# A change to a kernel

A Trainium2 kernel in raw Bass. Each change is traced through the code before it is run; then its result is given, and at the end why.

## The inputs

From the reference program:

~~~python
D_MODEL = 1024
BATCH = 1
SEQ = 256
DEPTH = 2
CHUNK = 64
N_MIXERS = 2
HEAD_SIZE = 64
N_HEADS = D_MODEL // HEAD_SIZE
D_FF = 4 * D_MODEL
CONV_WIDTH = 3
D_DECAY_LORA = 64
D_AAA_LORA = 64
D_MV_LORA = 32
D_GATE_LORA = 160
N_CONV_LAYERS = (DEPTH + 1) // 2
N_RWKV_LAYERS = DEPTH // 2
N_VRES = max(N_RWKV_LAYERS - 1, 0)
N_MOD = 6
NORM_EPS = 1e-6
GN_EPS = 64e-5
Q_BLOCK = 128
HEAD_DIM = 64
A_HEADS = D_MODEL // HEAD_DIM
A_KV_HEADS = 4
IDX_HEADS = 8
IDX_DIM = 64
TOPK_MAX = 256
B_HEADS = D_MODEL // HEAD_DIM
D_FF_2 = 4 * D_MODEL
ROPE_THETA = 10000.0
EPS = 1e-6
N_A = DEPTH // 2
N_B = DEPTH - N_A
A_Q = A_HEADS * HEAD_DIM
A_KV = A_KV_HEADS * HEAD_DIM
A_QI = IDX_HEADS * IDX_DIM
A_IN = A_Q + 2 * A_KV + A_QI + IDX_DIM + IDX_HEADS
A_SPLITS = [A_Q, A_Q + A_KV, A_Q + 2 * A_KV, A_Q + 2 * A_KV + A_QI, A_Q + 2 * A_KV + A_QI + IDX_DIM]
B_QK = B_HEADS * HEAD_DIM
B_KV_IN = 2 * B_QK + B_HEADS
_drawn_inputs = setup_inputs
def setup_inputs(seed=0):
    out = dict(first_inputs(seed))
    for name, value in second_inputs(seed + 1).items():
        if name != "x":
            out[name + "_2"] = value
    return out
def setup_inputs(seed=0):
    import zlib
    import numpy as np
    out = dict(_drawn_inputs(seed))
    spreads = {}
    factors = {'rw_w1': 6.603,
     'rw_w2': 5.769,
     'rw_a0': 2.797,
     'rw_a1': 3.127,
     'rw_a2': 2.884,
     'rw_ln_w': 2.964,
     'rw_ln_b': 4.306,
     'g_kv_2': 29.45,
     'g_attn_b_2': 28.976,
     'g_mlp_2': 4.816,
     'g_final_2': 30.468}
    for name, (base, spread) in spreads.items():
        noise = np.random.default_rng([zlib.crc32(name.encode()), seed]).standard_normal(out[name].shape)
        drawn = base * np.exp(spread * noise) if base else spread * noise
        out[name] = __import__('jax').numpy.asarray(drawn.astype(out[name].dtype))
    for name, factor in factors.items():
        out[name] = (out[name] * factor).astype(out[name].dtype)
    return out
~~~

## The kernel

This version passes the check below. Parts that the changes do not touch are left out, as marked.

~~~python
import itertools
from contextlib import ExitStack
import concourse.bass as bass
import numpy as np
from concourse import mybir
ALU = mybir.AluOpType
ACT = mybir.ActivationFunctionType
F32 = mybir.dt.float32
F32R = mybir.dt.float32r
AX_X = mybir.AxisListType.X
P = 128
SEQ = 256
D = 1024
KT = D // P
QT = SEQ // P
FF = 4 * D
GROUPS = FF // D
# ... lines 18 to 23 left out
UC = 256
UPD = D // UC
# ... lines 26 to 30 left out
NORM_EPS = 1e-6
# ... lines 32 to 85 left out
def build(nc, A, out):
    with ExitStack() as ctx:
        sems = {}
        def sem(name):
            if name not in sems:
                sems[name] = ctx.enter_context(nc.semaphore(name))
            return sems[name]
# ... lines 93 to 102 left out
        FM = [P, KT, SEQ]
# ... lines 104 to 109 left out
        stage_wide, w_hi_wide, w_lo_wide = ([as_wide(m) for m in ms] for ms in (stage, w_hi, w_lo))
# ... lines 111 to 114 left out
        z_hi, z_lo = (at(n, FM, o, F32R) for n, o in zip(("z_hi", "z_lo"), act_off[2:]))
# ... lines 116 to 128 left out
        small = new("small", [P, 64])
        norm_st = new("norm_st", [P, 16])
        ss_half = norm_st[:, 0:4].rearrange("p (a n) -> p a n", a=QT)
        ss_all, ms_half, ss_log, root, root_sq, rms = (norm_st[:, 4 + 2 * i:6 + 2 * i] for i in range(6))
# ... lines 133 to 145 left out
        QUERY = (slice(0, P), slice(P, PACK))
        HALF = D // 2
        xs_sq = at("xs_sq", [P, QT, D], sq_off)
        xs_rw = at("xs_rw", [P, QT, 2, D], act_off[2])[:, :, 0, :]
        junk_start, junk_later = at("junk_start", [P, 2, HALF], scr_off), at("junk_later", [P, 2, HALF], act_off[1])
        gated = at("gated", [P, 2, HALF], act_off[1] + 4096)
        junk_x, junk_f = at("junk_x", [P, 2, HALF], tmp_off), at("junk_f", [P, 2, HALF], r_off[1])
        gated_f = at("gated_f", [P, 2, HALF], tmp_off + 4096)
        gate_rows = [at(f"gate_row{i}", [P, D], o) for i, o in enumerate((sq_off + 4096, scr_off + 20 * 1024, sq_off + 4096, r_off[0]))]
        final_row, out_row = at("final_row", [P, D], r_off[0] + 4096), at("out_row", [P, D], r_off[0])
        vec_in = at("vec_in", [P, 3, P], scr_off + 8192)
        ada_off = act_off + [tmp_off] + r_off[0:3] + [r_off[4] + 1024]
        ada_buf = [at(f"ada_buf{i}", [P, 2, D], o) for i, o in enumerate(ada_off)]
        ada_row = [at(f"ada_row{i}", [P, 2 * P], r_off[5] + 4096 + 1024 * i) for i in range(2)]
# ... lines 160 to 165 stand in the diff
        conv_y = at("conv_y", [P, 2, SEQ], scr_off + 8320)
        zf = [at(f"zf{i}", [P, 2, SEQ], scr_off + 12 * 1024 + 2048 * i) for i in range(2)]
        relu_b = [at(f"relu{i}", [P, 2, SEQ], scr_off + 16 * 1024 + 2048 * i) for i in range(2)]
        up_sum = [at(f"up_sum{i}", [P, 2, SEQ], scr_off + 16 * 1024 + 2048 * i) for i in range(2)]
# ... lines 170 to 172 left out
        lora_w2 = at("lora_w2", [P, D], scr_off + 9216)
        lora_a2 = lora_w2
        lora_g2a = at("lora_g2a", [P, D], scr_off + 14336)
# ... lines 176 to 241 left out
        out_tok = at("out_tok", [P, QT, D], scr_off)
        assert top[0] <= nc.sbuf_usable_end, (top[0], nc.sbuf_usable_end)
        acc = [ctx.enter_context(nc.psum_tensor(f"acc{i}", [P, 2, SEQ], F32)) for i in range(4)]
        un_pair = ctx.enter_context(nc.psum_tensor("un", [P, 2, 2, SEQ], F32))
        side_pair = ctx.enter_context(nc.psum_tensor("side", [P, 2, 2, SEQ], F32))
        un = [un_pair[:, i, :, :] for i in range(2)]
# ... lines 248 to 261 left out
        def flat(b):
            return b[:, :, :].rearrange("p a s -> p (a s)")
# ... lines 264 to 271 left out
        def add_dense(w, n):
            first = len(units)
# ... lines 274 to 277 left out
        def add_wide(w, r0=0, order=((0, 0), (0, 1), (1, 0), (1, 1))):
            first = len(units)
# ... lines 280 to 284 left out
        def add_mlp(w1, w2):
            first = len(units)
# ... lines 287 to 293 left out
        U_CONV_OUT = add_wide(A["conv_w_out"][0])
        U_MLP = [add_mlp(A["mlp_w1"][0], A["mlp_w2"][0])]
# ... lines 296 to 298 left out
        U_RWO = add_wide(A["rw_w_o"][0], 0, BY_ROWS)
# ... lines 300 to 302 left out
        U_KI = add([(0, KI_COLS, cols(w_in_a, A_KI, KI_COLS)[0][2]), (KI_COLS, P, cols(w_in_a, A_QI, P - KI_COLS)[0][2])])
# ... lines 304 to 310 left out
        U_OA = add_wide(A["w_o_a_2"][0], 0, BY_ROWS)
        U_MLP.append(add_mlp(A["w_up_2"][0], A["w_down_2"][0]))
        U_F = add([(0, HEADS, cols(w_kv, 2 * D, HEADS)[0][2]), (HEADS, 32, cols(w_kv, 0, 32 - HEADS)[0][2])])
# ... lines 314 to 317 left out
        U_OB = add_wide(A["w_o_b_2"][0], 0, BY_ROWS)
# ... lines 319 to 322 left out
        NU = len(units)
        LAST = (U_CONV_OUT, U_MLP[0] + 28, U_RWO, U_MLP[1] + 28, U_OA, U_MLP[2] + 28, U_OB, U_MLP[3] + 28)
# ... lines 325 to 332 left out
        V_MLP = [13]
        V_RKV = V_MLP[0] + 16
        V_MLP.append(V_RKV + 12)
        V_A = V_MLP[1] + 16
# ... lines 337 to 343 left out
        N_CONV, N_MLP0, N_RW, N_MLP1, N_FIN1, N_A, N_MLP2, N_B, N_MLP3, N_OUT = range(10)
# ... lines 345 to 352 left out
        hi_made, lo_made, unit_done, un_free = (sem(n) for n in ("hi_made", "lo_made", "unit_done", "un_free"))
        VEC_DMAS = 2
        def freed(v):
            return v + 1
        TURNED = (N_CONV, N_MLP0, N_RW, N_MLP1, N_A, N_MLP2, N_B, N_MLP3)
        def xs_of(n):
            return xs_rw if n == N_RW else xs_sq
        def sq_base(n):
            return 4 * (n if n < N_A else n - 1)
        def x_done(n):
            return 4 * (n if n < N_A else n - 1)
        def pieces(n):
            by_half = [(0, 0), (1, 0), (0, 1), (1, 1)]
            return sorted(by_half) if n == N_CONV else by_half
        def sums_of(n):
            return N_FIN1 if n == N_A else n
        def x_piece(m, a, n):
            return m[:, a, HALF * n:HALF * (n + 1)]
# ... lines 371 to 437 left out
        HEAD = (slice(0, HD), slice(HD, P))
        def pair_banks(p):
            return (acc[0], acc[1]) if p < PAIRS_BESIDE else (un[0], un[1])
        four_banks = (acc[3], acc[2], acc[3], un[0])
        def two_pairs(b, at_=0):
            return flat(b)[:, at_:at_ + P].rearrange("p (q s) -> p q s", q=2)
        def half_bank(b, at_):
            return flat(b)[:, 2 * P * at_:2 * P * (at_ + 1)].rearrange("p (c q) -> p c q", c=CHUNKS)
        block = ctx.enter_context(nc.Block())
        ada_first_landed = [sem(f"ada_first_landed{i}") for i in range(ADA_FIRST)]
        ada_landed = [sem(f"ada_landed{i}") for i in range(ADA_RING)]
# ... lines 449 to 454 stand in the diff
                if u >= NSTAGE:
                    sp.wait_ge(lo_made, 2 * (u - NSTAGE + 1))
                for lo, hi, src in units[u]:
                    sp.dma_start(stage_wide[u % NSTAGE] if u in wide else stage[u % NSTAGE][:, :, lo:hi], src).then_inc(landed[u % NSTAGE], 32 // len(units[u]))
            def load_piece(k):
                i = ADA_LOADS.index(k)
                if i >= ADA_ONCE + ADA_RING:
                    last = ADA_LOADS[i - ADA_RING]
                    if is_weighed(last):
                        sp.wait_ge(ada_weighed, 2 * ada_read(last))
                    else:
                        sp.wait_ge(ada_used, ada_read(last))
                sp.dma_start(ada_buf[ada_slot(k)][:], ada_src(k)).then_inc(ada_landed[ada_slot(k) - ADA_ONCE], 16)
            def row_of(vec):
                return A["vec_table"][vec:vec + KT].rearrange("t q -> (t q)").unsqueeze(0).to_broadcast([P, D])
            for k in range(ADA_FIRST):
                sp.dma_start(ada_buf[ada_slot(k)][:], ada_src(k)).then_inc(ada_first_landed[k], 16)
                if k == 0:
                    sp.dma_start(vec_in[:, 0:2, :], A["vec_table"][0:2 * P].rearrange("(t r) q -> r t q", r=P)).then_inc(vec_loaded, 16)
                    sp.dma_start(vec_in[0:N_VEC - 2 * P, 2, :], A["vec_table"][2 * P:]).then_inc(vec_loaded, 16)
                    sp.dma_start(const[0][:], A["const_table"][:, CONST_AT[0]:CONST_AT[1]]).then_inc(const_in, 16)
                if k == 1:
                    sp.dma_start(x[:], A["x"][0].rearrange("(a p) d -> p a d", p=P)).then_inc(x_loaded, 16)
            for u in range(NU):
                if u == U_MLP[0] + 8:
                    sp.dma_start(const[1][:], A["const_table"][:, CONST_AT[1]:CONST_AT[2]]).then_inc(sem("const_mid_in"), 16)
                    sp.wait_ge(sem("x_ready"), x_done(N_MLP0))
                    for (lo, hi, _), name in zip(LORA_COLS, ("rw_w1", "rw_a1", "rw_g1")):
                        sp.dma_start(lora1[:, :, lo:hi], A[name][0].rearrange("(t p) n -> p t n", p=P)).then_inc(sem("lora1_loaded"), 16)
                if u == U_RWK + NSTAGE:
                    sp.wait_ge(sem("x_ready"), x_done(N_RW))
                    sp.dma_start(lora_w2[0:RD, :], A["rw_w2"][0]).then_inc(lora_loaded, 16)
                    sp.dma_start(lora_w2[RD:RD + RA, :], A["rw_a2"][0]).then_inc(lora_loaded, 16)
                    sp.dma_start(lora_g2a[:, :], A["rw_g2"][0, 0:P, :]).then_inc(lora_loaded, 16)
                    last_g2 = A["rw_g2"][0, P:RG, :].rearrange("r (g i c) -> g r i c", g=4, c=P)
                    for g in range(4):
                        sp.dma_start(lora_g2b[32 * g:32 * g + 32, :, :], last_g2[g]).then_inc(lora_loaded, 16)
                if u == U_MLP[1] + UPD:
                    sp.wait_ge(sem("x_ready"), x_done(N_MLP1))
                    sp.dma_start(const[2][:], A["const_table"][:, CONST_AT[2]:]).then_inc(const_b_in, 16)
                    sp.dma_start(final_row[:], row_of(VEC_FINAL)).then_inc(sem("final_row_in"), 16)
                if u == U_MLP[3] + UPD:
                    sp.wait_ge(sem("x_ready"), x_done(N_MLP3))
                    sp.dma_start(out_row[:], row_of(VEC_GFIN)).then_inc(sem("out_row_in"), 16)
                if u == U_F:
                    sp.wait_ge(sem("x_ready"), x_done(N_MLP2))
                    sp.dma_start(b_f[:], A["b_f_2"].unsqueeze(0).to_broadcast([P // HEADS, HEADS])).then_inc(bf_loaded, 16)
                load_unit(u)
                if u == NSTAGE - 1:
                    for k in ADA_LOADS[ADA_FIRST:ADA_FIRST + ADA_RING]:
# ... lines 505 to 519 stand in the diff
        zf_ready, z_hi_made, z_lo_made, relu_ready = (sem(n) for n in ("zf_ready", "z_hi_made", "z_lo_made", "relu_ready"))
        lora1_scaled, lora1_done, lora1_out, lora1_turned, lora2_done, lora2_out = (
            sem(n) for n in ("lora1_scaled", "lora1_done", "lora1_out", "lora1_turned", "lora2_done", "lora2_out"))
        xx_ready, mix_ready, mix_hi, mix_lo = (sem(n) for n in ("xx_ready", "mix_ready", "mix_hi", "mix_lo"))
        ka_mixed, kk0_ready, kksq_ready, ss_done, ss_ready, ss_root = (sem(n) for n in ("ka_mixed", "kk0_ready", "kksq_ready", "ss_done", "ss_ready", "ss_root"))
# ... lines 525 to 542 left out
        def _(pool):
            G = nc.gpsimd
            chain = sem("pool_chain")
            count = [0]
            def link(ins):
                count[0] += 1
                ins.then_inc(chain, 1)
                pool.wait_ge(chain, count[0])
            pool.wait_ge(sem("lora1_loaded"), 16 * 3)
            pool.wait_ge(ada_summed, len(WEIGHED_SETS))
            for lo, hi, which in LORA_COLS:
                mu = vecT[:, VEC_MU + 8 * which:VEC_MU + 8 * which + 8].unsqueeze(2).to_broadcast([P, KT, hi - lo])
                G.tensor_tensor(lora1_mu[:, :, lo:hi], lora1[:, :, lo:hi], mu, ALU.mult).then_inc(lora1_scaled, 1)
            for m in range(KT):
                pool.wait_ge(mix_hi, m + 1)
                G.tensor_tensor(h_lo[:, m, :], mixf[:, m % 4, :], h_hi[:, m, :].bitcast(F32), ALU.subtract).then_inc(mix_lo, 1)
            pool.wait_ge(sem("rw_ready"), 1)
            pool.wait_ge(un_free, freed(V_RKV + 7))
# ... lines 561 to 631 left out
            for r in range(N_ROPE):
                n = 1 if r == ROPE_KI else 2
                pool.wait_ge(un_free, freed(V_A + ROPE_USE[r]))
                if r:
                    pool.wait_ge(sem("rope_done"), r)
                G.tensor_tensor(rope_c[:, 0:n, :], rope_in[r % 2][:, 0:n, :], cos_root.unsqueeze(1).to_broadcast([P, n, SEQ]), ALU.mult)\
                    .then_inc(sem("cos_done"), 1)
                if r in (ROPE_Q, ROPE_Q + 1):
                    u = U_QA + 2 + r - ROPE_Q
                    pool.wait_ge(lo_made, 2 * u)
                    for s in range(2):
                        pool.wait_ge(hi_made, 2 * u + s + 1)
                        G.tensor_tensor(w_lo[u % 2][:, W_HALF[s], :], stage[u % NSTAGE][:, W_HALF[s], :], w_hi[u % 2][:, W_HALF[s], :].bitcast(F32),
                                        ALU.subtract).then_inc(lo_made, 1)
            pool.wait_ge(sem("cumk_ready"), 8)
            for p in range(PAIRS):
                if p >= 2:
                    pool.wait_ge(logits_read, PAIRS + p - 1)
                for qt in range(QT):
# ... lines 651 to 656 stand in the diff
            def split_half(u, s):
                if u >= NU:
                    return
                n = unit_cols(u)
                if s == 0:
                    act.wait_ge(landed[u % NSTAGE], 32 * (u // NSTAGE + 1))
                    if u >= 2:
                        act.wait_ge(unit_done, u - 1)
                half = W_HALF[s]
                if u == U_F:
                    A_(four_of(w_hi[u % 2], half), four_times(stage[u % NSTAGE], half), ACT.Copy).then_inc(hi_made, 1)
                    return
                A_(w_hi[u % 2][:, half, 0:n], stage[u % NSTAGE][:, half, 0:n], ACT.Copy).then_inc(hi_made, 1)
            def split(u):
                split_half(u, 0)
                split_half(u, 1)
            chain = sem("act_chain")
            count = [0]
            def link(ins):
                count[0] += 1
                ins.then_inc(chain, 1)
                act.wait_ge(chain, count[0])
# ... lines 679 to 681 left out
            def square(n, k):
                if n == N_CONV:
                    act.wait_ge(x_loaded, 16)
                else:
                    act.wait_ge(x_ready, x_done(n) - 4 + k + 1)
                a, h = pieces(n)[k]
                if k >= 2:
                    act.wait_ge(sq_ready, sq_base(n) + k - 1)
                junk = junk_start if n == N_CONV else junk_x if n in DEFERRED or n == N_FIN1 else junk_later
                A_(junk[:, k % 2, :], x_piece(x, a, h), ACT.Square, accum_out=ss_half[:, a, h:h + 1])\
                    .then_inc(sq_ready, 1)
            def norm_root(n, a):
                act.wait_ge(ss_summed, QT * n + a + 1)
                A_(ss_log[:, a:a + 1], ss_all[:, a:a + 1], ACT.Ln, bias=eps_norm, scale=1.0 / D).then_inc(log_done, 1)
                act.wait_ge(log_done, QT * n + a + 1)
                A_(root[:, a:a + 1], ss_log[:, a:a + 1], ACT.Exp, scale=-0.5).then_inc(root_ready, 1)
            def scale_high(n, a):
                if n in TURNED:
                    act.wait_ge(rms_ready, QT * n + a + 1)
                    A_(x_piece(xs_of(n), a, 1), x_piece(x, a, 1), ACT.Copy, scale=rms[:, a:a + 1]).then_inc(xs_high_made, 1)
            def norm_stats(n):
                for a in range(QT):
                    for k in range(4):
                        if pieces(n)[k][0] == a:
                            square(n, k)
                    norm_root(n, a)
                    scale_high(n, a)
            def last_splits(u, n):
                if u != U_RWO:
                    split(u + 2)
                    split(u + 3)
# ... lines 713 to 729 stand in the diff
                    a, h = pieces(n)[k]
                    act.wait_ge(scaled_made, k + 1)
                    if k >= 2:
                        act.wait_ge(sq_f_ready, k - 1)
                    A_(junk_f[:, k % 2, :], x_piece(xs_sq, a, h), ACT.Square, accum_out=ss_f[:, a, h:h + 1]).then_inc(sq_f_ready, 1)
            def both_roots(n):
                act.wait_ge(ss_summed, QT * n + QT)
                A_(ss_log, ss_all, ACT.Ln, bias=eps_norm, scale=1.0 / D).then_inc(log_done, QT)
                act.wait_ge(log_done, QT * n + QT)
                A_(root, ss_log, ACT.Exp, scale=-0.5).then_inc(root_ready, QT)
            def tiles_high(n, tiles, dst, gain_):
                for t in tiles:
                    act.wait_ge(turned, KT * TURNED.index(n) + (4 if t < 4 else 8))
                    if t >= 6:
                        act.wait_ge(h_lo_made, H_BASE[n] + h_lows(n, t - 2, dst is z_hi))
                    elif dst is z_hi:
                        act.wait_ge(h_lo_made, H_BASE[n] + KT)
                    A_(dst[:, t, :], raw_tile(t), ACT.Copy, scale=gain_[:, t:t + 1]).then_inc(h_hi_made, 1)
# ... lines 748 to 786 left out
            def row_copy(r, low, high):
                act.wait_ge(row_done, r + 1)
                A_(gate_rows[r][:, 0:HALF], flat(low), ACT.Copy)
                A_(gate_rows[r][:, HALF:D], flat(high), ACT.Copy).then_inc(row_out, 1)
            def z_split(zc, j):
                act.wait_ge(zf_ready, zf_count(zc))
                A_(z_hi[:, 2 * j:2 * j + 2, :], zf[zc % 2][:], ACT.Copy).then_inc(z_hi_made, 1)
            def evac(u, v, dst, scale=1.0):
                act.wait_ge(unit_done, u + 1)
                A_(dst, un[v % 2][:], ACT.Copy, scale=scale).then_inc(un_free, 1)
            def mlp(m, n_next, gain_next=None):
                u, v, zc = U_MLP[m], V_MLP[m], Z_MLP[m]
                for g in range(GROUPS):
                    for j in range(UPD):
                        uu = u + 2 * UPD * g + j
                        if m == 0:
                            act.wait_ge(unit_done, uu + 1)
                            A_(relu_b[j % 2][:], un[(v + j) % 2][:], ACT.Relu).then_inc(relu_ready, 1)
                        else:
                            act.wait_ge(unit_done, uu + 1)
                            A_(up_sum[j % 2][:], up_pair[j % 2][:, :, 1, :], ACT.Copy).then_inc(low_copied, 1)
# ... lines 808 to 810 left out
                        else:
                            split_half(uu + 2, 0)
                            z_split(zc + UPD * g + j, j)
                            split_half(uu + 2, 1)
                            if m == 0 and g == GROUPS - 1:
# ... lines 816 to 818 left out
                        if g == 0 and m >= 2:
                            n = N_MLP[m]
                            if j < 2:
                                square(n, 2 * j)
                                square(n, 2 * j + 1)
                            elif j == 2:
                                both_roots(n)
                    if g < GROUPS - 1:
                        for j in range(UPD):
                            split(u + 2 * UPD * g + UPD + j + 2)
                            if m == 0:
# ... lines 830 to 835 stand in the diff
                if i is None:
                    return
                k = ADA_PIECES * ADA_ORDER[i] + ADA_PIECES - 1
                if is_weighed(k):
# ... lines 840 to 844 left out
                A_(ada_row[i % 2][:], ada_sums(i)[:, i % 2, :], ACT.Copy).then_inc(ada_copied, 1)
            load_tables(6)
            act.wait_ge(un_free, freed(V_VEC))
            A_(small[:, 8:16], vecT[:, VEC_C:VEC_C + KT], ACT.Exp, scale=-1.0).then_inc(silu_e, 1)
            norm_stats(N_CONV)
            copy_set(0)
            copy_set(1)
            norm_split(N_CONV, gain[:, 0, :], mods[0][:, 0:8], between=0)
# ... lines 853 to 867 left out
            def mix_split(m):
                act.wait_ge(mix_ready, m + 1)
                A_(mix_dst[m // KT][:, m % KT, :], mixf[:, m % 4, :], ACT.Copy).then_inc(mix_hi, 1)
# ... lines 871 to 1007 left out
            def pair_exps(b, p):
# ... lines 1009 to 1012 left out
                for o in range(2):
                    for qt in range(QT):
                        A_(pair_probs[p % 2][:, o, QUERY[qt]], pair_logit[p % 2][:, o, QUERY[qt]], ACT.Exp, bias=st[:, 0, qt, o:o + 1],
                           accum_out=st[:, 1, qt, o:o + 1]).then_inc(exp_done, 1)
# ... lines 1017 to 1142 left out
        def _(dve):
# ... lines 1144 to 1146 left out
            def link(ins):
                count[0] += 1
                ins.then_inc(chain, 1)
                dve.wait_ge(chain, count[0])
            def split_half(u, s):
                if u >= NU:
                    return
                n = unit_cols(u)
                dve.wait_ge(hi_made, 2 * u + s + 1)
                half = W_HALF[s]
                if u == U_F:
                    V.tensor_tensor(four_of(w_lo[u % 2], half), four_times(stage[u % NSTAGE], half), four_of(w_hi[u % 2], half).bitcast(F32),
                                    ALU.subtract).then_inc(lo_made, 1)
                    return
                V.tensor_tensor(w_lo[u % 2][:, half, 0:n], stage[u % NSTAGE][:, half, 0:n], w_hi[u % 2][:, half, 0:n].bitcast(F32),
                                ALU.subtract).then_inc(lo_made, 1)
            def split(u):
                split_half(u, 0)
                split_half(u, 1)
            def norm_rms(n, a):
                dve.wait_ge(sq_ready, sq_base(n) + (4 if a else 2 if n == N_CONV else 3))
                c = slice(a, a + 1)
                V.tensor_tensor(ss_all[:, c], ss_half[:, a, 0:1], ss_half[:, a, 1:2], ALU.add).then_inc(ss_summed, 1)
                dve.wait_ge(ss_summed, QT * n + a + 1)
                link(V.tensor_scalar(ms_half[:, c], ss_all[:, c], -0.5 / D, -0.5 * NORM_EPS, ALU.mult, ALU.add))
                dve.wait_ge(root_ready, QT * n + a + 1)
                link(V.scalar_tensor_tensor(out=root_sq[:, c], in0=root[:, c], scalar=ms_half[:, c], in1=root[:, c], op0=ALU.mult, op1=ALU.mult))
                V.scalar_tensor_tensor(out=rms[:, c], in0=root_sq[:, c], scalar=1.5, in1=root[:, c], op0=ALU.add, op1=ALU.mult).then_inc(rms_ready, 1)
                dve.wait_ge(rms_ready, QT * n + a + 1)
            def scale_low(n, a):
                for lo, hi in ((0, HALF),) if a == 0 else ((0, HALF // 2), (HALF // 2, HALF)):
                    V.tensor_scalar(xs_of(n)[:, a, lo:hi], x[:, a, lo:hi], rms[:, a:a + 1], None, ALU.mult).then_inc(xs_low_made, 1)
# ... lines 1179 to 1191 left out
            def both_rms(n, dst):
                both_sums(n)
                dve.wait_ge(ss_summed, QT * n + QT)
                link(V.tensor_scalar(ms_half, ss_all, -0.5 / D, -0.5 * NORM_EPS, ALU.mult, ALU.add))
                dve.wait_ge(root_ready, QT * n + QT)
                link(V.tensor_tensor(root_sq, root, root, ALU.mult))
                link(V.tensor_tensor(root_sq, root_sq, ms_half, ALU.mult))
                V.scalar_tensor_tensor(out=dst, in0=root_sq, scalar=1.5, in1=root, op0=ALU.add, op1=ALU.mult).then_inc(rms_ready, QT)
                dve.wait_ge(rms_ready, QT * n + QT)
            def tiles_low(n, tiles, hi, lo, gain_):
                for t in tiles:
                    dve.wait_ge(h_hi_made, H_BASE[n] + h_lows(n, t, hi is z_hi))
                    V.scalar_tensor_tensor(out=lo[:, t, :], in0=raw_tile(t), scalar=gain_[:, t:t + 1], in1=hi[:, t, :].bitcast(F32),
                                           op0=ALU.mult, op1=ALU.subtract).then_inc(h_lo_made, 1)
            def norm_split(n, gain_, shift, later=None, between=None):
                base = H_BASE[n]
                def full(t):
                    dve.wait_ge(turned, KT * TURNED.index(n) + t + 1)
# ... lines 1210 to 1226 left out
            def residual(n, k, row, weight=None):
                a, h = pieces(n)[k]
                y, old = flat(acc[2 * h + a]), x_piece(x, a, h)
                if weight is not None:
                    V.scalar_tensor_tensor(out=old, in0=y, scalar=weight[:, a:a + 1], in1=old, op0=ALU.mult, op1=ALU.add).then_inc(x_ready, 1)
                    return
                if row is not None:
                    g = gated_f if n == N_FIN1 else gated
                    dve.wait_ge(row_out, row + 1)
                    link(V.tensor_tensor(g[:, k % 2, :], y, gate_rows[row][:, HALF * h:HALF * (h + 1)], ALU.mult))
                    y = g[:, k % 2, :]
                V.tensor_tensor(old, y, old, ALU.add).then_inc(x_ready, 1)
            def last_residuals(u, n, row, between=None, weight=None):
                if u != U_RWO:
                    split(u + 2)
                dve.wait_ge(unit_done, u + (3 if u == U_RWO else 2))
                residual(n, 0, row, weight)
                residual(n, 1, row, weight)
                if u != U_RWO:
# ... lines 1246 to 1279 stand in the diff
                if n == N_A:
                    a, h = pieces(n)[k]
                    if k == 0:
                        dve.wait_ge(sem("final_row_in"), 16)
                    dve.wait_ge(x_ready, x_done(s_) - 4 + k + 1)
                    V.tensor_tensor(x_piece(xs_sq, a, h), x_piece(x, a, h), final_row[:, HALF * h:HALF * (h + 1)], ALU.mult).then_inc(scaled_made, 1)
            def last_deferred(u, n, gain_, row=None, weight=None):
                if u in (U_OA, U_OB):
                    dve.wait_ge(unit_done, u + 3)
                    input_piece(n, 0, row, weight)
                    input_piece(n, 1, row, weight)
                    split_half(u + 4, 0)
                    dve.wait_ge(first_done, LAST.index(u) + 1)
                    input_piece(n, 2, row, weight)
                    tiles_low(n, range(2), h_hi, h_lo, gain_)
                    dve.wait_ge(unit_done, u + 4)
# ... lines 1296 to 1302 left out
                dve.wait_ge(unit_done, u + 2)
# ... lines 1304 to 1308 left out
                dve.wait_ge(first_done, LAST.index(u) + 1)
                input_piece(n, 2, row, weight)
                dve.wait_ge(unit_done, u + 4)
                input_piece(n, 3, row, weight)
                if n == N_A:
# ... lines 1314 to 1317 left out
                    V.tensor_tensor(rms_both, rms, rms_fin, ALU.mult).then_inc(both_ready, 1)
                    for a in range(QT):
                        V.tensor_scalar(x[:, a, :], xs_sq[:, a, :], rms_fin[:, a:a + 1], None, ALU.mult).then_inc(final_made, 1)
# ... lines 1321 to 1326 left out
            def mlp(m, n_next, row, gain_next=None):
                u, v, zc = U_MLP[m], V_MLP[m], Z_MLP[m]
                for g in range(GROUPS):
                    for j in range(UPD):
                        uu = u + 2 * UPD * g + j
                        k = zc + UPD * g + j
                        if m == 0:
# ... lines 1334 to 1337 left out
                            V.engine_nop().then_inc(un_free, 1)
                        else:
                            dve.wait_ge(low_copied, 4 * GROUPS * (m - 1) + UPD * g + j + 1)
                            V.tensor_tensor(up_sum[j % 2][:], up_pair[j % 2][:, :, 0, :], up_sum[j % 2][:], ALU.add).then_inc(un_free, 1)
                            dve.wait_ge(un_free, freed(v + UPD * g + j))
# ... lines 1343 to 1347 left out
                        else:
                            split_half(uu + 2, 0)
                            z_split(k, j)
                            split_half(uu + 2, 1)
# ... lines 1352 to 1354 left out
                        if g == 0 and j == 2 and m >= 2:
                            both_rms(N_MLP[m], rms)
                            V.tensor_tensor(rms_square, rms, rms, ALU.mult).then_inc(square_ready, 1)
                            dve.wait_ge(square_ready, m - 1)
                    if g == GROUPS - 1:
# ... lines 1360 to 1365 stand in the diff
                    for j in range(UPD):
                        split(u + 2 * UPD * g + UPD + j + 2)
                        if m == 0:
                            weigh(S_MLP + 2 * UPD * g + UPD + j)
                            add_set(ADDED_AT.get(S_MLP + 2 * UPD * g + UPD + j))
            V.memset(eps_norm, NORM_EPS)
            V.memset(eps_group, GN_EPS)
            dve.wait_ge(tp_done, 1)
            V.tensor_copy(vecT[:], flat(un[0])[:, 0:N_VEC]).then_inc(un_free, 1)
            dve.wait_ge(silu_e, 1)
            link(V.tensor_scalar(small[:, 16:24], small[:, 8:16], 1.0, None, ALU.add))
            link(V.reciprocal(small[:, 24:32], small[:, 16:24]))
            V.tensor_tensor(c_silu, vecT[:, VEC_C:VEC_C + KT], small[:, 24:32], ALU.mult).then_inc(silu_ready, 1)
# ... lines 1379 to 1764 left out
        def _(pe):
            MM = nc.tensor.matmul
            def three(out, hi_l, lo_l, hi_r, lo_r, start, stop):
                MM(out, hi_l, hi_r, start=start, stop=False, skip_group_check=True)
                MM(out, hi_l, lo_r, start=False, stop=False, skip_group_check=True)
                return MM(out, lo_l, hi_r, start=False, stop=stop, skip_group_check=True)
# ... lines 1771 to 1773 left out
            def unit(u, bank, xs, ready=None, tokens=False, first=True, last=True, kts=range(KT)):
                xh, xl = xs
                wh, wl = w_hi[u % 2], w_lo[u % 2]
# ... lines 1777 to 1791 left out
            def up_unit(u, pair, ready=None):
                wh, wl = w_hi[u % 2], w_lo[u % 2]
# ... lines 1794 to 1803 left out
            def wide_unit(u, j, ready=None, first=True, last=True, blocks=range(QT), rows=range(KT // 2)):
                h, k = j // 2, j % 2
                wh, wl = w_hi_wide[u % 2], w_lo_wide[u % 2]
                for a in blocks:
                    y, q = flat(acc[2 * h + a]), slice(P * a, P * a + P)
                    for i in rows:
                        kt = KT // 2 * k + i
                        if a == 0:
                            if i % 2 == 0:
                                pe.wait_ge(lo_made, 2 * u + i // 2 + 1)
                            if ready is not None:
                                ready(kt)
                        MM(y, z_hi[:, kt, q], wh[:, i, :], start=(first and kt == 0), stop=False, skip_group_check=True)
                        MM(y, z_hi[:, kt, q], wl[:, i, :], start=False, stop=False, skip_group_check=True)
                        ins = MM(y, z_lo[:, kt, q], wh[:, i, :], start=False, stop=(last and kt == KT - 1), skip_group_check=True)
                    if a == 0 and last and j == 3 and kt == KT - 1:
                        ins.then_inc(first_done, 1)
                if blocks[-1] == QT - 1 and rows[-1] == KT // 2 - 1:
                    ins.then_inc(unit_done, 1)
# ... lines 1823 to 1838 left out
            def turn_next(n, t):
                if t < 4:
                    if t == 0:
                        pe.wait_ge(xs_high_made, QT * (TURNED.index(n) + 1))
                    turn_tile(n, 4 + t, 0)
                    turn_tile(n, 4 + t, 1)
            def row_of_columns(r, columns, low, high):
# ... lines 1846 to 1848 left out
                ins.then_inc(row_done, 1)
            def keep_warm(v, n):
                free_bank(v)
                for _ in range(n):
                    MM(flat(un[v % 2]), ident, const[0][:, 0:2 * SEQ], start=True, stop=True)
            def turn_raw(n, tiles):
# ... lines 1855 to 1857 left out
                else:
                    pe.wait_ge(x_ready, x_done(n) - 4 + half)
                if tiles[0] == 0 and n == N_A:
                    pe.wait_ge(row_out, 4)
                for t in tiles:
                    for a in range(QT):
                        ins = nc.tensor.transpose(raw_tile(t)[:, P * a:P * a + P], (xs_sq if n == N_A else x)[:, a, P * t:P * t + P], ident)
                    ins.then_inc(turned, 1)
            def root_to_row(columns):
# ... lines 1867 to 1876 stand in the diff
            def h_ready(n):
                base = H_BASE[n]
                def ready(kt):
                    if n in DEFERRED:
                        if kt == (2 if n in N_MLP else 4):
                            turn_raw(n, range(4, KT))
                        pe.wait_ge(h_lo_made, base + h_lows(n, kt))
                    else:
                        pe.wait_ge(h_lo_made, base + kt + 1)
                        turn_next(n, kt)
                return ready
            def z_ready(zc):
                return lambda kt: pe.wait_ge(z_lo_made, zc + kt // 2 + 1) if kt % 2 == 0 else None
            def ada_products(k):
                s, q = k // ADA_PIECES, k % ADA_PIECES
                i = ADA_ORDER.index(s)
# ... lines 1893 to 2073 left out
            def output_rows(count):
                for u, a, i in itertools.islice(rwo_rows, count):
                    wide_unit(U_RWO + u, 2 * u, rwo_ready, blocks=range(a, a + 1), rows=range(i, i + 1))
# ... lines 2077 to 2213 left out
            def pair_values(b, p, v, z0):
# ... lines 2215 to 2219 left out
                bank = four_banks[p // 2][:, p % 2, :]
# ... lines 2221 to 2229 left out
            wh, wl = w_hi[U_KI % 2], w_lo[U_KI % 2]
            bank = un[V_A % 2]
# ... lines 2232 to 2326 left out
            wh, wl = w_hi[U_F % 2], w_lo[U_F % 2]
# ... lines 2328 to 2414 left out
~~~

## The check

Each version is built for the chip and then run in the instruction-level simulator with its race detector on. The run must end, and the outputs must be finite and agree with the reference within bounds. A version can fail by a data race, a semaphore race, a deadlock, NaN or inf, wrong values, a read of memory that it has not written, or a refusal by the build. The simulator fills memory that was never written with NaN and refuses most reads of bytes that still belong to an earlier tile.

## Change 1, to the kernel above

~~~diff
--- before.py
+++ after.py
@@ -160,6 +160,8 @@
         ada_sum = [at(f"ada_sum{i}", [P, D], r_off[3] + 4096 * i) for i in range(2)]
         c_silu = small[:, 0:8]
         eps_norm, eps_group = small[:, 32:33], small[:, 33:34]
+        ss_last, ln_bias, ms_bias = (small[:, i:i + 1] for i in (36, 37, 38))
+        LAST_COLS = (slice(HALF, HALF + UC), slice(HALF + UC, D))
         b_gate = at("b_gate", FM, scr_off + 16 * 1024)
         PADT = SEQ + 2
         u_pad = at("u_pad", [P, KT, PADT], scr_off)
@@ -449,6 +451,8 @@
         ada_used, ada_weighed, ada_summed, ada_copied, ada_turned, ada_added = (
             sem(n) for n in ("ada_used", "ada_weighed", "ada_summed", "ada_copied", "ada_turned", "ada_added"))
         const_mid_in = sem("const_mid_in")
+        out_v = out[0].rearrange("(a p) d -> p a d", p=P)
+        out_made, gained = (sem(n) for n in ("out_made", "gained"))
         @block.sync
         def _(sp):
             def load_unit(u):
@@ -505,15 +509,16 @@
                         load_piece(k)
                 for k in PIECES_BEHIND.get(u, ()):
                     load_piece(k)
-            out_v = out[0].rearrange("(a p) d -> p a d", p=P)
-            for k, (a, n) in enumerate(pieces(N_CONV)):
-                sp.wait_ge(sem("out_made"), k + 1)
-                sp.dma_start(x_piece(out_v, a, n), x_piece(out_tok, a, n)).then_inc(sem("stored"), 16)
+            sp.wait_ge(gained, QT + 1)
+            sp.dma_start(x_piece(out_v, 0, 0), x_piece(out_tok, 0, 0)).then_inc(sem("stored"), 16)
+            for a in range(QT):
+                sp.wait_ge(out_made, a + 1)
+                sp.dma_start(x_piece(out_v, a, 1), x_piece(out_tok, a, 1)).then_inc(sem("stored"), 16)
             sp.wait_ge(sem("stored"), 16 * 4)
         tp_done, x_ready = sem("tp_done"), sem("x_ready")
         sq_ready, ss_summed, log_done, root_ready, rms_ready = (sem(n) for n in ("sq_ready", "ss_summed", "log_done", "root_ready", "rms_ready"))
         xs_low_made, xs_high_made, turned, first_done = (sem(n) for n in ("xs_low_made", "xs_high_made", "turned", "first_done"))
-        row_done, row_out, out_made, final_made = (sem(n) for n in ("row_done", "row_out", "out_made", "final_made"))
+        row_done, row_out, final_made = (sem(n) for n in ("row_done", "row_out", "final_made"))
         scaled_made, sq_f_ready, both_ready, square_ready, root_row_done, root_row_out, tables_made = (
             sem(n) for n in ("scaled_made", "sq_f_ready", "both_ready", "square_ready", "root_row_done", "root_row_out", "tables_made"))
         full_made, h_hi_made, h_lo_made = (sem(n) for n in ("full_made", "h_hi_made", "h_lo_made"))
@@ -651,6 +656,13 @@
                     ins = G.tensor_tensor(pair_bias[p % 2][:, :, QUERY[qt]], causal[:, QUERY[qt]].unsqueeze(1).to_broadcast([P, 2, KEYS[qt]]),
                                           cum_k[:, 2 * p:2 * p + 2, 0:KEYS[qt]], ALU.add)
                 ins.then_inc(sem("bias_ready"), 1)
+            pool.wait_ge(sem("out_row_in"), 16)
+            for a in range(QT):
+                pool.wait_ge(x_ready, x_done(N_OUT) - 4 + a + 1)
+                G.tensor_tensor(x_piece(out_tok, a, 0), x_piece(x, a, 0), out_row[:, 0:HALF], ALU.mult).then_inc(gained, 1)
+            pool.wait_ge(rms_ready, QT * N_OUT + 1)
+            pool.wait_ge(gained, 1)
+            G.tensor_scalar(x_piece(out_tok, 0, 0), x_piece(out_tok, 0, 0), rms[:, 0:1], None, ALU.mult).then_inc(gained, 1)
         @block.scalar
         def _(act):
             A_ = nc.scalar.activation
@@ -713,17 +725,32 @@
                 square(n, 0)
                 square(n, 1)
                 split(u + 4)
-                if n in TURNED:
-                    square(n, 2)
-                    square(n, 3)
-                    both_roots(n)
-                    scale_high(n, 0)
-                    scale_high(n, 1)
-                    return
-                for a in range(QT):
-                    square(n, 2 + a)
-                    norm_root(n, a)
-                    scale_high(n, a)
+                square(n, 2)
+                square(n, 3)
+                both_roots(n)
+                scale_high(n, 0)
+                scale_high(n, 1)
+            def output_splits(u):
+                n = N_OUT
+                split(u + 2)
+                split(u + 3)
+                square(n, 0)
+                square(n, 1)
+                square(n, 2)
+                norm_root(n, 0)
+                for c, total in zip(range(2), (ss_half[:, 1, 1:2], ss_last)):
+                    act.wait_ge(x_ready, x_done(n) - 4 + 4 + c)
+                    act.wait_ge(sq_ready, sq_base(n) + 2 + c)
+                    A_(junk_later[:, 1, UC * c:UC * (c + 1)], x[:, 1, LAST_COLS[c]], ACT.Square, accum_out=total).then_inc(sq_ready, 1)
+                act.wait_ge(ss_summed, QT * n + 2)
+                act.wait_ge(sq_ready, sq_base(n) + 5)
+                A_(ss_log[:, 1:2], ss_last, ACT.Ln, bias=ln_bias, scale=1.0 / D).then_inc(log_done, 1)
+                act.wait_ge(log_done, QT * n + 2)
+                A_(root[:, 1:2], ss_log[:, 1:2], ACT.Exp, scale=-0.5).then_inc(root_ready, 1)
+                act.wait_ge(rms_ready, QT * n + 2)
+                act.wait_ge(gained, QT)
+                link(A_(x_piece(out_tok, 1, 0), x_piece(out_tok, 1, 0), ACT.Copy, scale=rms[:, 1:2]))
+                act.dma_start(x_piece(out_v, 1, 0), x_piece(out_tok, 1, 0)).then_inc(sem("stored"), 16)
             def squares(n, k):
                 square(sums_of(n), k)
                 if n == N_A:
@@ -830,6 +857,8 @@
                                 copy_set(COPIED_AT.get(S_MLP + 2 * UPD * g + UPD + j))
                     elif n_next in DEFERRED:
                         last_deferred(u + 2 * UPD * g + UPD, n_next, gain_next)
+                    elif n_next == N_OUT:
+                        output_splits(u + 2 * UPD * g + UPD)
                     else:
                         last_splits(u + 2 * UPD * g + UPD, n_next)
             def copy_set(i):
@@ -1246,34 +1275,57 @@
                     split(u + 3)
                 if between is not None:
                     between()
-                if n in TURNED:
-                    dve.wait_ge(first_done, LAST.index(u) + 1)
-                    residual(n, 2, row, weight)
-                    split_half(u + 4, 0)
-                    dve.wait_ge(unit_done, u + 4)
-                    residual(n, 3, row, weight)
-                    if n == N_RW:
-                        split_half(u + 4, 1)
-                    both_rms(n, rms)
-                    for a in range(QT):
-                        scale_low(n, a)
-                    return
-                split(u + 4)
+                dve.wait_ge(first_done, LAST.index(u) + 1)
+                residual(n, 2, row, weight)
+                split_half(u + 4, 0)
+                dve.wait_ge(unit_done, u + 4)
+                residual(n, 3, row, weight)
+                if n == N_RW:
+                    split_half(u + 4, 1)
+                both_rms(n, rms)
                 for a in range(QT):
-                    if a == 0:
-                        dve.wait_ge(first_done, LAST.index(u) + 1)
-                    else:
-                        dve.wait_ge(unit_done, u + 4)
-                    residual(n, 2 + a, row, weight)
-                    norm_rms(n, a)
-                    if n in TURNED:
-                        scale_low(n, a)
-                    else:
-                        if a == 0:
-                            dve.wait_ge(sem("out_row_in"), 16)
-                        for h in range(2):
-                            V.scalar_tensor_tensor(out=x_piece(out_tok, a, h), in0=x_piece(x, a, h), scalar=rms[:, a:a + 1],
-                                                   in1=out_row[:, HALF * h:HALF * (h + 1)], op0=ALU.mult, op1=ALU.mult).then_inc(out_made, 1)
+                    scale_low(n, a)
+            def output_rows(u, weight):
+                n = N_OUT
+                split(u + 2)
+                dve.wait_ge(unit_done, u + 2)
+                residual(n, 0, None, weight)
+                residual(n, 1, None, weight)
+                split(u + 3)
+                def last_residual(c):
+                    V.scalar_tensor_tensor(out=x[:, 1, LAST_COLS[c]], in0=flat(acc[3])[:, UC * c:UC * (c + 1)], scalar=weight[:, 1:2],
+                                           in1=x[:, 1, LAST_COLS[c]], op0=ALU.mult, op1=ALU.add).then_inc(x_ready, 1)
+                def out_piece(a):
+                    V.scalar_tensor_tensor(out=x_piece(out_tok, a, 1), in0=x_piece(x, a, 1), scalar=rms[:, a:a + 1],
+                                           in1=out_row[:, HALF:D], op0=ALU.mult, op1=ALU.mult).then_inc(out_made, 1)
+                def refined(a):
+                    c = slice(a, a + 1)
+                    dve.wait_ge(root_ready, QT * n + a + 1)
+                    link(V.scalar_tensor_tensor(out=root_sq[:, c], in0=root[:, c], scalar=ms_half[:, c], in1=root[:, c], op0=ALU.mult, op1=ALU.mult))
+                    V.scalar_tensor_tensor(out=rms[:, c], in0=root_sq[:, c], scalar=1.5, in1=root[:, c], op0=ALU.add, op1=ALU.mult).then_inc(rms_ready, 1)
+                    dve.wait_ge(rms_ready, QT * n + a + 1)
+                dve.wait_ge(first_done, LAST.index(u) + 1)
+                residual(n, 2, None, weight)
+                dve.wait_ge(sq_ready, sq_base(n) + 3)
+                V.tensor_tensor(ss_all[:, 0:1], ss_half[:, 0, 0:1], ss_half[:, 0, 1:2], ALU.add).then_inc(ss_summed, 1)
+                dve.wait_ge(ss_summed, QT * n + 1)
+                link(V.tensor_scalar(ms_half[:, 0:1], ss_all[:, 0:1], -0.5 / D, -0.5 * NORM_EPS, ALU.mult, ALU.add))
+                dve.wait_ge(first_done, len(LAST) + 1)
+                last_residual(0)
+                refined(0)
+                dve.wait_ge(unit_done, u + 4)
+                last_residual(1)
+                dve.wait_ge(sq_ready, sq_base(n) + 4)
+                link(V.tensor_tensor(ss_all[:, 1:2], ss_half[:, 1, 0:1], ss_half[:, 1, 1:2], ALU.add))
+                V.tensor_scalar(ln_bias, ss_all[:, 1:2], 1.0 / D, NORM_EPS, ALU.mult, ALU.add).then_inc(ss_summed, 1)
+                dve.wait_ge(ss_summed, QT * n + 2)
+                link(V.tensor_scalar(ms_bias, ln_bias, -0.5, None, ALU.mult))
+                dve.wait_ge(sem("out_row_in"), 16)
+                out_piece(0)
+                dve.wait_ge(sq_ready, sq_base(n) + 5)
+                link(V.tensor_scalar(ms_half[:, 1:2], ss_last, -0.5 / D, ms_bias, ALU.mult, ALU.add))
+                refined(1)
+                out_piece(1)
             def input_piece(n, k, row, weight):
                 s_ = sums_of(n)
                 residual(s_, k, row, weight)
@@ -1360,6 +1412,8 @@
                         weight = rms_square if m >= 2 else None
                         if n_next in DEFERRED:
                             last_deferred(u + 2 * UPD * g + UPD, n_next, gain_next, row, weight)
+                        elif n_next == N_OUT:
+                            output_rows(u + 2 * UPD * g + UPD, weight)
                         else:
                             last_residuals(u + 2 * UPD * g + UPD, n_next, row, weight=weight)
                         continue
@@ -1867,10 +1921,21 @@
                 for a in range(QT):
                     ins = MM(flat(acc[0])[:, P * a:P * a + P], columns[:, a:a + 1].to_broadcast([P, P]), ident, start=True, stop=True)
                 ins.then_inc(root_row_done, 1)
+            def last_columns(u):
+                wh, wl, q = w_hi_wide[u % 2], w_lo_wide[u % 2], slice(P, 2 * P)
+                for done, c in zip((first_done, unit_done), (slice(0, UC), slice(UC, 2 * UC))):
+                    for i in range(KT // 2):
+                        kt = KT // 2 + i
+                        ins = three(flat(acc[3])[:, c], z_hi[:, kt, q], z_lo[:, kt, q], wh[:, i, c], wl[:, i, c], False, kt == KT - 1)
+                    ins.then_inc(done, 1)
             def last_units(u, ready, first=True, turn=None):
                 for j in range(UPD):
                     if j == UPD - 1 and turn is not None:
                         turn_raw(turn, range(4))
+                    if u + j == NU - 1:
+                        wide_unit(u + j, j, first=first, blocks=range(1))
+                        last_columns(u + j)
+                        continue
                     wide_unit(u + j, j, ready if j < 2 else None, first=first)
                     if u == U_CONV_OUT:
                         ada_piece(S_OUT + j)
~~~

### Trace

1. The hunks, in order.
 - Views: `ss_last, ln_bias, ms_bias` are columns 36 to 38 of `small`; `LAST_COLS` is two column slices, 512:768 and 768:1024.
 - Ahead of the SP block: the view `out_v` and the semaphore `out_made` move there, and the semaphore `gained` is new.
 - SP tail: three stores; a fourth moves to ACT; `stored` still ends at 64.
 - `out_made` leaves the later tuple.
 - Pool tail: three products into `out_tok`, on `x_ready`, `rms_ready` and `gained`.
 - ACT: `last_splits` keeps only the turned branch; new `output_splits` covers squares, Ln, Exp, a scale and a store.
 - ACT `mlp`: dispatch for `N_OUT`.
 - DVE: `last_residuals` keeps the turned branch; new `output_rows` covers residuals from `acc`, sums and pieces.
 - DVE `mlp`: dispatch for `N_OUT`.
 - PE: new `last_columns`, which splits the last block of unit NU-1 into two column halves of `acc[3]`; `last_units` calls it.

2. Columns 36 to 38 of `small`. Printed users are 0:8, 8:16, 16:24, 24:32, 32 and 33. Other users may be in left-out lines, so nothing more can be said. Writers under the new names: ACT writes `ss_last` through `accum_out=total` at c=1; DVE writes `ln_bias` and `ms_bias`. Each is written before its first read, as step 5 shows.

3. Dispatch. Does the shortened `last_residuals` or `last_splits` still meet an n outside `TURNED`? Of the ten norms, only `N_FIN1` and `N_OUT` are outside. `N_FIN1` is reached through `sums_of(N_A)` in the deferred path, and `N_OUT` now has its own branch. The dropped `split(u + 4)` has u+4 = NU, where `split_half` returns at `if u >= NU`.

4. PE counts. For j=3, `wide_unit(u + j, j, first=first, blocks=range(1))` runs a=0 only. It waits on `lo_made` for both row pairs and increments `first_done`, which reaches 8 (`LAST` has eight entries). `blocks[-1]` is 0, so `unit_done` is not touched. Then `last_columns` runs c=0:256 for i=0..3 (kt 4 to 7), three matmuls each, 12 in all, and the last increments `first_done` to 9. Then c=256:512 takes 12 more, and the last increments `unit_done`. Waits `first_done` 8, `first_done` `len(LAST) + 1` = 9, and `unit_done` u+4 are all met. `start` is False throughout, so sums from j=2 continue and no bits are cleared. Columns, rows and `q` match `wide_unit` with h=1, k=1, a=1.

5. ACT against DVE counts. `sq_base(9)` = 32 and `x_done(9)` = 32.
 - Squares 0, 1, 2 wait `x_ready` 29, 30, 31 and bring `sq_ready` to 35. `norm_root(n, 0)` waits `ss_summed` 19, which DVE posts after `sq_ready` 35.
 - c=0 waits `x_ready` 32 and `sq_ready` 34, giving 36; c=1 waits `x_ready` 33 and `sq_ready` 35, giving 37.
 - DVE posts `x_ready` 29 to 31 by `residual` and 32, 33 by `last_residual`. `ss_all[:, 1:2]` waits 36, and the `ms_half` update waits 37.
 - Is there a cycle? DVE `refined(0)` needs `root_ready` 19, whose ACT work precedes c=0 and needs only `ss_summed` 19. `last_residual(0)` precedes `refined(0)` and needs only PE. ACT then needs `ss_summed` 20, posted after `sq_ready` 36. No cycle exists.

6. Values. `ln_bias` is the partial sum / D + eps, and Ln takes `ss_last` / D + `ln_bias`, the full mean square plus eps. `ms_bias` is -0.5 of it, and `ms_half[:, 1:2]` adds -0.5 `ss_last` / D. The refinement is the one in `norm_rms`. `ms_bias` is fenced by `link`, `ms_half` too. The arithmetic agrees with the old form. Output pieces are x times rms times `out_row` in either multiplication order.

7. Pool and stores. Products a=0 and a=1 wait `x_ready` 29 and 30, the h=0 residuals, and read `out_row` after `out_row_in`. The scale waits `rms_ready` 19 and `gained` 1; each core rereads its own partitions. ACT waits `gained` 2 before scaling `out_tok[:, 1, 0:512]`, and SP waits 3. All `gained` increments come from one Pool queue. All operands are SBUF, as the Trainium skill's GPSIMD page demands. ACT's store follows a `link`; `stored` gathers 16 four times. `out_tok` takes 8 KiB at `scr_off`; the printed buffers that live in this last phase start at or above `scr_off + 12 * 1024`, apart from left-out ones.

8. `junk_later[:, 1, ...]`: square 1 wrote that half, and c=0 waits `sq_ready` 34, which covers it. The c=0 and c=1 columns are disjoint. This closes.

9. PSUM. `acc` is made as `[P, 2, SEQ]` F32: 2 × 256 × 4 = 2048 bytes per partition, exactly one bank. Who touches `acc[3]` after `first_done` 9? DVE runs `dve.wait_ge(first_done, len(LAST) + 1)` then `last_residual(0)`, reading `flat(acc[3])[:, 0:256]` on all 128 partitions. PE, having posted that increment, issues at once its 12 matmuls into `flat(acc[3])[:, 256:512]`, also on 128 partitions. Nothing on PE waits for DVE between them: `last_columns` has no `wait_ge`.

 The bytes are disjoint, but is the bank? It is the same bank and the same four quadrants. The skill's PSUM page says two engines on one bank × quadrant at once raise a collision even at disjoint columns, that the hardware does not arbitrate, and that the guard must go by bank rather than address.

10. Could the two miss each other in time? The second half is 12 matmuls of 256 columns, over a microsecond even at one column per 2.4 GHz cycle. DVE's preceding work, `residual(n, 2)` and a few small operations gated by `first_done` 8, can run during the first half, so its read can begin soon after the increment. Even if DVE is late, no semaphore orders the pair: the read waits for 9, not for `unit_done`. The printed `wide_unit` keeps its two blocks in separate banks (`acc[2 * h + a]`), so the earlier `first_done` hand-off of `acc[2]` while PE writes `acc[3]` lacked this fault. `last_residual(1)` waits `unit_done` u+4, by which time PE is finished, so it is clean.

11. Weighing. Counts, arithmetic, stores and wait chains hold. The one fault met is the read of `acc[3]` by DVE while PE still writes that bank, unordered on every schedule and likely overlapping in time. What remains unseen is the left-out use of `small` 36 to 38 and of the scratch region. The forecast is a PSUM bank conflict, reported as a race; the remaining doubt is whether the detector judges by bank or only by bytes, since by bytes the halves are disjoint.

Verdict before the run: it fails with a data race (chance of passing: 24 in 100).

### Result

The version failed with a data race.

~~~text
PsumBankConflict: PSUM bank conflict (core 0): DVE READ(acc3) and the earlier PE WRITE(acc3) both use PSUM bank 3, partitions 0-31, and nothing orders them: the earlier instruction is PE instruction #8906 and engine DVE is only synchronized with PE instructions through #8894.
Prior Instruction I-15961 :  PE Matmult out=[dt.float32@acc3_set+256:[[512, 128], [1, 256]]] in=[dt.float32r@w_hi1_54_set+1792:[[2048, 128], [1, 256]], dt.float32r@z_lo_60_set+1920:[[2048, 128], [1, 128]]] start_tensor_calc=False stop_tensor_calc=True tile_size=(128, 128) tile_position=(0, 0)  update:S[unit_done]++1
Current Instruction I-5851 : DVE TensorScalarPtr wait:S[first_done]>=9 out=[dt.float32@x_57_set+1536:[[2048, 128], [1, 256]]] in=[dt.float32@acc3_set:[[512, 128], [1, 256]], dt.float32@small_70_set+53:[[64, 128], [1, 1]], dt.float32@x_57_set+1536:[[2048, 128], [1, 256]]] op0=AluOpType.mult reverse0=False op1=AluOpType.add reverse1=False apply_transpose=False is_tensor_scalar_addr=False is_scalar_tensor_tensor=True is_tensor_tensor_scan=False negate_second_output=False  update:S[x_ready]++1
~~~

## Trying a fix

Step 9 found it: DVE I-5851 reads `acc3` at `first_done` 9 while PE I-15961 writes its columns 256 to 511 in bank 3. The read must wait for `unit_done` u+4; `acc[3]` carries sums from earlier matmuls, so the wait is simpler than moving half.

~~~diff
--- before.py
+++ after.py
@@ -1311,8 +1311,7 @@
                 dve.wait_ge(ss_summed, QT * n + 1)
                 link(V.tensor_scalar(ms_half[:, 0:1], ss_all[:, 0:1], -0.5 / D, -0.5 * NORM_EPS, ALU.mult, ALU.add))
-                dve.wait_ge(first_done, len(LAST) + 1)
-                last_residual(0)
                 refined(0)
                 dve.wait_ge(unit_done, u + 4)
+                last_residual(0)
                 last_residual(1)
                 dve.wait_ge(sq_ready, sq_base(n) + 4)
~~~

`unit_done` u+4 comes from the last matmul into `acc[3]`, so both reads follow every write to that bank. `refined(0)` moves ahead and needs only `root_ready` 19, whose ACT work rests on `x_ready` 31 and `ss_summed` 19, so no cycle arises. All `x_ready` counts stay, and the ninth `first_done` increment merely goes unused. The doubt is a second fault hidden by the first, in the left-out uses of `small` or the scratch region. Chance of passing: 84 in 100.

The patched version passed the check.

The pass confirms that reading `acc[3]` only after `unit_done` u+4 removes the conflict, and that no second fault was hidden behind it in this check; the patched version was not run on a chip. The patch cures the fault. It gives up the overlap of `last_residual(0)`, and of the ACT square that follows it, with PE's second 12 matmuls. The wait for `unit_done` is not the only order that would serve: PE could instead hold its second 12 matmuls until `last_residual(0)` has read the first half.

## Why change 1 failed

The deciding rule stands in the Trainium skill's PSUM page: guard by bank × quadrant, not by address. Before the change, `dve.wait_ge(unit_done, u + 4)` stood in front of the last read of `acc[3]`.

A chip could be harmed too, where the two accesses overlap in time: that page measures a TensorE write against a VectorE read on one bank × quadrant, disjoint columns included, as `PSUM_COLLISION`, status 1004, and says that colliding reads mostly return wrong data. This kernel on a chip: not run.

The trace in hindsight. The forecast was right, and step 9 decided it. The message's gap, 8906 − 8894 = 12, matches step 4's 12 matmuls per half.

The open doubt of step 11, whether the detector judges by bank or by bytes, is settled: the message names bank 3 and partitions 0-31, not bytes. Steps 2 and 7 left open what the left-out lines do with columns 36 to 38 of `small` and with the scratch region; the patched version keeps those views and passes the check, so no fault showed there. Step 10's timing argument was not needed, since the message reports missing order.

To carry over. When a change splits one PSUM accumulator's columns so that another engine can read the first part early, check that the parts lie in different banks, or that semaphores order the read against every matmul into the same bank and quadrant: it waits for the earlier ones, and any later one waits for the read.
